# Row-norm broadcast through DRAM, later SSD decay preparation, and late-row normalisation split across FFN steps

A Trainium2 kernel in Tile, reviewed for correctness before it was run.

## The reference

~~~python
import math
import jax, jax.numpy as jnp
from jax import lax
import numpy as np
D_MODEL = 1024
BATCH = 1
SEQ = 2048
DEPTH = 1
LRU_WIDTH = D_MODEL
LRU_BLOCKS = 16
LRU_BLOCK_W = LRU_WIDTH // LRU_BLOCKS
LRU_C = 8.0
CONV_K = 4
SSD_HEAD_DIM = 64
SSD_INNER = D_MODEL
SSD_HEADS = SSD_INNER // SSD_HEAD_DIM
SSD_GROUPS = 2
SSD_HPG = SSD_HEADS // SSD_GROUPS
SSD_STATE = 128
SSD_CHUNK = 128
MIX_WIDTH = LRU_WIDTH + SSD_INNER
SPLITS = (LRU_WIDTH, LRU_WIDTH, SSD_INNER, SSD_INNER,
          SSD_GROUPS * SSD_STATE, SSD_GROUPS * SSD_STATE, SSD_HEADS)
IN_COLS = sum(SPLITS)
SSD_CONV_CH = SSD_INNER + 2 * SSD_GROUPS * SSD_STATE
D_FF = -(-8 * D_MODEL // (3 * 256)) * 256
EPS = 1e-6
kernel_name = "hymba_style_rglru_ssd_hybrid"
def rms_norm(x, w):
    xf = x.astype(jnp.float32)
    y = xf * lax.rsqrt(jnp.mean(xf * xf, axis=-1, keepdims=True) + EPS)
    return (y * w.astype(jnp.float32)).astype(x.dtype)
def causal_depthwise_conv(x, w, b):
    K = w.shape[0]
    T = x.shape[1]
    xp = jnp.pad(x, ((0, 0), (K - 1, 0), (0, 0)))
    y = b + xp[:, 0:T] * w[0]
    for k in range(1, K):
        y = y + xp[:, k:k + T] * w[k]
    return y
def rg_lru(x, w_a, b_a, w_x, b_x, lam):
    bsz, T, W = x.shape
    xf = x.astype(jnp.float32)
    xb = xf.reshape(bsz, T, LRU_BLOCKS, LRU_BLOCK_W)
    r = jax.nn.sigmoid(jnp.einsum("btki,kij->btkj", xb, w_a.astype(jnp.float32)).reshape(bsz, T, W) + b_a.astype(jnp.float32))
    i = jax.nn.sigmoid(jnp.einsum("btki,kij->btkj", xb, w_x.astype(jnp.float32)).reshape(bsz, T, W) + b_x.astype(jnp.float32))
    log_a = -LRU_C * r * jax.nn.softplus(-lam.astype(jnp.float32))
    a = jnp.exp(log_a)
    u = jnp.sqrt(-jnp.expm1(2.0 * log_a)) * (i * xf)
    def combine(left, right):
        a1, b1 = left
        a2, b2 = right
        return a1 * a2, a2 * b1 + b2
    _, h = lax.associative_scan(combine, (a, u), axis=1)
    return h.astype(x.dtype)
def segsum(a):
    L = a.shape[-1]
    cs = jnp.cumsum(a, axis=-1)
    diff = cs[..., :, None] - cs[..., None, :]
    mask = jnp.tril(jnp.ones((L, L), dtype=bool))
    return jnp.where(mask, diff, -jnp.inf)
def ssd_chunked(xs, a, Bm, Cm):
    b, t, g, e, p = xs.shape
    n = Bm.shape[-1]
    c = t // SSD_CHUNK
    xs = xs.reshape(b, c, SSD_CHUNK, g, e, p)
    Bm = Bm.reshape(b, c, SSD_CHUNK, g, n)
    Cm = Cm.reshape(b, c, SSD_CHUNK, g, n)
    a = a.reshape(b, c, SSD_CHUNK, g, e).transpose(0, 3, 4, 1, 2)
    a_cs = jnp.cumsum(a, axis=-1)
    Lmat = jnp.exp(segsum(a))
    scores = jnp.einsum("bclgn,bcsgn->bgcls", Cm, Bm)
    M = scores[:, :, None] * Lmat
    y_diag = jnp.einsum("bgecls,bcsgep->bclgep", M, xs)
    decay_states = jnp.exp(a_cs[..., -1:] - a_cs)
    states = jnp.einsum("bclgn,bgecl,bclgep->bcgepn", Bm, decay_states, xs)
    chunk_a = jnp.pad(a_cs[..., -1], ((0, 0), (0, 0), (0, 0), (1, 0)))
    decay_chunk = jnp.exp(segsum(chunk_a))
    states = jnp.concatenate([jnp.zeros_like(states[:, :1]), states], axis=1)
    prev_states = jnp.einsum("bgezc,bcgepn->bzgepn", decay_chunk, states)[:, :-1]
    y_off = jnp.einsum("bclgn,bcgepn,bgecl->bclgep", Cm, prev_states, jnp.exp(a_cs))
    return (y_diag + y_off).reshape(b, t, g, e, p)
def setup_inputs(seed: int = 0) -> dict:
    key = jax.random.key(seed)
    ks = jax.random.split(key, 24)
    f32 = jnp.float32
    L = DEPTH
    def nrm(k, shape, scale):
        return jax.random.normal(k, shape, f32) * scale
    def gain(k, shape):
        return 1.0 + 0.05 * jax.random.normal(k, shape, f32)
    x = jax.random.normal(ks[0], (BATCH, SEQ, D_MODEL), f32)
    a_init = jax.random.uniform(ks[9], (L, LRU_WIDTH), f32, 0.9, 0.999)
    s = a_init ** (1.0 / LRU_C)
    lru_lambda = jnp.log(s) - jnp.log1p(-s)
    dt0 = jnp.exp(jax.random.uniform(ks[13], (L, SSD_HEADS), f32, math.log(1e-3), math.log(1e-1)))
    ssd_dt_bias = dt0 + jnp.log(-jnp.expm1(-dt0))
    ssd_a_log = jnp.log(jax.random.uniform(ks[14], (L, SSD_HEADS), f32, 1.0, 16.0))
    return {
        "x": x,
        "pre_mix_norm": gain(ks[1], (L, D_MODEL)),
        "w_in": nrm(ks[2], (L, D_MODEL, IN_COLS), D_MODEL ** -0.5),
        "lru_conv_w": nrm(ks[3], (L, CONV_K, LRU_WIDTH), CONV_K ** -0.5),
        "lru_conv_b": nrm(ks[4], (L, LRU_WIDTH), 0.01),
        "lru_wa": nrm(ks[5], (L, LRU_BLOCKS, LRU_BLOCK_W, LRU_BLOCK_W), LRU_BLOCK_W ** -0.5),
        "lru_ba": nrm(ks[6], (L, LRU_WIDTH), 0.01),
        "lru_wx": nrm(ks[7], (L, LRU_BLOCKS, LRU_BLOCK_W, LRU_BLOCK_W), LRU_BLOCK_W ** -0.5),
        "lru_bx": nrm(ks[8], (L, LRU_WIDTH), 0.01),
        "lru_lambda": lru_lambda,
        "lru_out_norm": gain(ks[10], (L, LRU_WIDTH)),
        "ssd_conv_w": nrm(ks[11], (L, CONV_K, SSD_CONV_CH), CONV_K ** -0.5),
        "ssd_conv_b": nrm(ks[12], (L, SSD_CONV_CH), 0.01),
        "ssd_dt_bias": ssd_dt_bias,
        "ssd_a_log": ssd_a_log,
        "ssd_d": gain(ks[15], (L, SSD_HEADS)),
        "ssd_out_norm": gain(ks[16], (L, SSD_INNER)),
        "w_out": nrm(ks[17], (L, MIX_WIDTH, D_MODEL), MIX_WIDTH ** -0.5),
        "post_mix_norm": gain(ks[18], (L, D_MODEL)),
        "pre_ffn_norm": gain(ks[19], (L, D_MODEL)),
        "w_gate": nrm(ks[20], (L, D_MODEL, D_FF), D_MODEL ** -0.5),
        "w_up": nrm(ks[21], (L, D_MODEL, D_FF), D_MODEL ** -0.5),
        "w_down": nrm(ks[22], (L, D_FF, D_MODEL), D_FF ** -0.5),
        "post_ffn_norm": gain(ks[23], (L, D_MODEL)),
    }
def reference(x, pre_mix_norm, w_in, lru_conv_w, lru_conv_b, lru_wa, lru_ba, lru_wx, lru_bx,
              lru_lambda, lru_out_norm, ssd_conv_w, ssd_conv_b, ssd_dt_bias, ssd_a_log, ssd_d,
              ssd_out_norm, w_out, post_mix_norm, pre_ffn_norm, w_gate, w_up, w_down, post_ffn_norm):
    bsz, T, _ = x.shape
    offs = np.cumsum((0,) + SPLITS)
    for li in range(DEPTH):
        h = rms_norm(x, pre_mix_norm[li])
        proj = h @ w_in[li]
        lru_x = proj[..., offs[0]:offs[1]]
        lru_gate = proj[..., offs[1]:offs[2]]
        ssd_z = proj[..., offs[2]:offs[3]]
        ssd_xbc = proj[..., offs[3]:offs[6]]
        ssd_dt = proj[..., offs[6]:offs[7]]
        lx = causal_depthwise_conv(lru_x, lru_conv_w[li], lru_conv_b[li])
        lh = rg_lru(lx, lru_wa[li], lru_ba[li], lru_wx[li], lru_bx[li], lru_lambda[li])
        y_lru = rms_norm(lh * jax.nn.gelu(lru_gate), lru_out_norm[li])
        xbc = jax.nn.silu(causal_depthwise_conv(ssd_xbc, ssd_conv_w[li], ssd_conv_b[li]))
        sx = xbc[..., :SSD_INNER].astype(jnp.float32).reshape(bsz, T, SSD_GROUPS, SSD_HPG, SSD_HEAD_DIM)
        sB = xbc[..., SSD_INNER:SSD_INNER + SSD_GROUPS * SSD_STATE].astype(jnp.float32).reshape(bsz, T, SSD_GROUPS, SSD_STATE)
        sC = xbc[..., SSD_INNER + SSD_GROUPS * SSD_STATE:].astype(jnp.float32).reshape(bsz, T, SSD_GROUPS, SSD_STATE)
        dt = jax.nn.softplus(ssd_dt.astype(jnp.float32) + ssd_dt_bias[li].astype(jnp.float32))
        dt = dt.reshape(bsz, T, SSD_GROUPS, SSD_HPG)
        A = -jnp.exp(ssd_a_log[li].astype(jnp.float32)).reshape(SSD_GROUPS, SSD_HPG)
        y = ssd_chunked(sx * dt[..., None], dt * A, sB, sC)
        y = y + ssd_d[li].astype(jnp.float32).reshape(SSD_GROUPS, SSD_HPG)[..., None] * sx
        y = y.reshape(bsz, T, SSD_INNER).astype(x.dtype)
        y_ssd = rms_norm(y * jax.nn.silu(ssd_z), ssd_out_norm[li])
        mix = jnp.concatenate([y_lru, y_ssd], axis=-1) @ w_out[li]
        x = x + rms_norm(mix, post_mix_norm[li])
        h = rms_norm(x, pre_ffn_norm[li])
        f = (jax.nn.silu(h @ w_gate[li]) * (h @ w_up[li])) @ w_down[li]
        x = x + rms_norm(f, post_ffn_norm[li])
    return x
_drawn_inputs = setup_inputs
def setup_inputs(seed=0):
    import zlib
    import numpy as np
    out = dict(_drawn_inputs(seed))
    spreads = {}
    factors = {'lru_ba': 8.0, 'lru_bx': 8.0, 'ssd_conv_b': 6.925, 'ssd_d': 5.554}
    for name, (base, spread) in spreads.items():
        noise = np.random.default_rng([zlib.crc32(name.encode()), seed]).standard_normal(out[name].shape)
        drawn = base * np.exp(spread * noise) if base else spread * noise
        out[name] = __import__('jax').numpy.asarray(drawn.astype(out[name].dtype))
    for name, factor in factors.items():
        out[name] = (out[name] * factor).astype(out[name].dtype)
    return out
~~~

## The kernel before

This version passed the check below.

Parts that the change does not touch are left out, as marked.

~~~python
from contextlib import ExitStack
import concourse.bass as bass
import concourse.tile as tile
from concourse import mybir
from concourse.masks import make_identity, make_upper_triangular
from concourse._compat import with_exitstack
F32 = mybir.dt.float32
F32R = mybir.dt.float32r
AF = mybir.ActivationFunctionType
ALU = mybir.AluOpType
PSUM = bass.MemoryType.PSUM
DRAM = bass.MemoryType.DRAM
P = 128
T = 2048
D = 1024
KD = D // P
TB = 1024
NB = T // TB
HB = 512
NC = TB // P
NH = 16
FF = 2816
NF = FF // P
EPS = 1e-6
NT4 = 9
HQ = 60
WARM = 24
WS = ((0, 2, 2, 0, 0, 0, 0, 0), (0, 2, 2, 1, 1, 1, 0, 0))
KF = NF // 2
SITES = (1, 1, 0, 1)
T_LX, T_LG, T_Z, T_X, T_B, T_C, T_DT = 0, 8, 16, 24, 32, 34, 36
PK = {}
_o = 0
for _n, _w in (("g_pre", 8), ("lcw", 32), ("lcb", 8), ("ba", 8), ("bx", 8), ("lam", 8), ("lon", 8),
               ("scw", 48), ("scb", 12), ("sd", 8), ("son", 8), ("g_ffn", 8)):
    PK[_n] = (_o, _w)
    _o += _w
NPK = _o
@with_exitstack
def hybrid_layer(ctx: ExitStack, tc: tile.TileContext, x, xT, w_in, w_dt, pack, heads, rows, wa, wx, w_out, w_gu, w_dn, out):
    nc = tc.nc
    v, a, te, g, sy = nc.vector, nc.scalar, nc.tensor, nc.gpsimd, nc.sync
    const = ctx.enter_context(tc.tile_pool(name="const", bufs=1))
    small = ctx.enter_context(tc.tile_pool(name="small", bufs=2))
    rawp = ctx.enter_context(tc.tile_pool(name="rawp", bufs=4))
    splp = ctx.enter_context(tc.tile_pool(name="splp", bufs=4))
    hxs = ctx.enter_context(ExitStack())
    hxp = hxs.enter_context(tc.tile_pool(name="hxp", bufs=32))
    dram = ctx.enter_context(tc.tile_pool(name="dram", bufs=1, space=DRAM))
    g_dr = dram.tile([NC * NB, P, 16, P], F32, name="g_dr")
    x1_dr = dram.tile([T, D], F32, name="x1_dr")
    acc_dr = dram.tile([P, TB], F32, name="acc_dr")
    cs_dr = dram.tile([NB, NH, TB], F32, name="cs_dr")
    h_dr = [[dram.tile([P, 4, HB], F32, name=f"h_dr{b}_{o}") for o in range(7)] for b in range(NB)]
    f_dr = [[dram.tile([P, KF, HB], F32, name=f"f_dr{b}_{o}") for o in range(7)] for b in range(NB)]
    t_dr = [dram.tile([P, KF, HB], F32, name=f"t_dr{o}") for o in range(4)]
    pk = const.tile([P, NPK], F32, name="pk")
    def par(n, i=0, w=None):
        o, full = PK[n]
        return pk[:, o + i:o + i + (w or 1)]
    hd = const.tile([P, 2 * NH], F32, name="hd")
    lam = const.tile([P, 8], F32, name="lam")
    a.dma_start(out=pk, in_=pack)
    ident = const.tile([P, P], F32, name="ident")
    make_identity(nc, ident)
    ones = const.tile([P, P], F32, name="ones")
    v.memset(ones, 1.0)
    warm = const.tile([P, 1], F32, name="warm")
    a.activation(out=warm, in_=ones[:, 0:1], func=AF.Sqrt)
    r12 = const.tile([P, 2, NC * NB], F32, name="r12")
    def rstd_of(ss, out, n, more=EPS):
        s = small.tile([P, 8], F32, name="rs_s")[:, :n]
        y = small.tile([P, 8], F32, name="rs_y")[:, :n]
        t = small.tile([P, 8], F32, name="rs_t")[:, :n]
        vv = small.tile([P, 8], F32, name="rs_v")[:, :n]
        v.tensor_scalar(out=vv, in0=ss, scalar1=1.0 / D, scalar2=more, op0=ALU.mult, op1=ALU.add)
        a.activation(out=s, in_=vv, func=AF.Sqrt)
        v.reciprocal(out=y, in_=s)
# ... lines 79 to 82 left out
    def softplus_small(pool, xin, out, shape):
        t = [pool.tile(shape, F32, name=f"sp{i}") for i in range(4)]
# ... lines 85 to 98 left out
    def rms_of(acc, r):
        ps = pq.tile([P, NC, P], F32, name="pq")
        for c in range(NC):
            te.matmul(ps[:, c, 0:1], lhsT=acc[:, c * P:(c + 1) * P], rhs=ones[:, 0:1], start=True, stop=True)
        st = small.tile([P, NC], F32, name="ss_t")
        v.tensor_copy(out=st, in_=ps[:, :, 0])
        rstd_of(st, r, NC)
    def sumsq(b, j, acc):
        rms_of(acc, r12[:, j, b * NC:(b + 1) * NC])
    def raw_tile():
        return rawp.tile([P, D], F32, name="raw")
    def split(raw, w=D):
        hi = splp.tile([P, D], F32R, name="s_hi")[:, :w]
        lo = splp.tile([P, D], F32R, name="s_lo")[:, :w]
        a.copy(out=hi, in_=raw)
        v.tensor_sub(out=lo, in0=raw, in1=hi.bitcast(F32))
        return hi, lo
    def mm3(o, wh, wl, hi, lo, start, stop):
        te.matmul(o, lhsT=wh, rhs=hi, start=start, stop=False)
        te.matmul(o, lhsT=wh, rhs=lo, start=False, stop=False)
        te.matmul(o, lhsT=wl, rhs=hi, start=False, stop=stop)
    def bc(ap, shape):
        return ap.broadcast_to(shape)
    mp = ctx.enter_context(ExitStack())
    pp = mp.enter_context(tc.tile_pool(name="pp", bufs=2, space=PSUM))
    pq = mp.enter_context(tc.tile_pool(name="pq", bufs=2, space=PSUM))
    def load_xT(tiles, b, hh, k2):
        t0 = b * TB + hh * HB
        sy.dma_start(out=tiles[k2], in_=xT[2 * k2:2 * k2 + 2, :, t0:t0 + HB].rearrange("k p t -> p k t"))
    def spread(r, lo, n, tmp):
        dg = tmp.rearrange("p (c t) -> p c t", t=P)[:, 0:n]
        v.tensor_tensor(out=dg, in0=bc(ident[:, None, :], [P, n, P]), in1=bc(r[:, lo:lo + n, None], [P, n, P]), op=ALU.mult)
        ps = pq.tile([P, TB], F32, name="pq")
        for h in range(n // 4):
            te.matmul(ps[:, h * HB:(h + 1) * HB], lhsT=ones, rhs=tmp[:, h * HB:(h + 1) * HB], start=True, stop=True)
        return ps
    def build_hT(hT, xt, hh, gain=False):
        for k in range(KD):
            z = xt[k // 2][:, k % 2]
            hi = hxp.tile([P, HB], F32R, name="hx")
            lo = hxp.tile([P, HB], F32R, name="hx")
            if gain:
                a.activation(out=hi, in_=z, func=AF.Copy, scale=par("g_pre", k))
                v.scalar_tensor_tensor(out=lo, in0=z, scalar=par("g_pre", k), in1=hi.bitcast(F32),
                                       op0=ALU.mult, op1=ALU.subtract)
            else:
                a.copy(out=hi, in_=z)
                v.tensor_sub(out=lo, in0=z, in1=hi.bitcast(F32))
            hT[k, hh] = (hi, lo)
    def half_product(ps, w, hT, hh, ks=range(KD)):
        wh, wl = w
        o = ps[:, hh * HB:(hh + 1) * HB]
        for k in ks:
            c = slice(k * P, (k + 1) * P)
            if wl is None:
                te.matmul(o, lhsT=wh[:, c], rhs=hT[k, hh][0], start=(k == 0), stop=False)
                te.matmul(o, lhsT=wh[:, c], rhs=hT[k, hh][1], start=False, stop=(k == KD - 1))
            else:
                mm3(o, wh[:, c], wl[:, c], *hT[k, hh], k == 0, k == KD - 1)
    def col_product(ps, w, hT, hook=None):
        for hh in range(2):
            if hh and hook:
                hook()
            half_product(ps, w, hT, hh)
    class Stream:
        def __init__(self, order, load, ahead):
# ... lines 165 to 175 left out
    def load_in(idx):
        raw = raw_tile()
        if idx != T_DT:
            sy.dma_start(out=raw, in_=w_in[idx])
            return split(raw)
        sy.dma_start(out=raw[:, 0:2 * NH * KD].rearrange("p (k c) -> p k c", c=2 * NH), in_=w_dt)
        r3 = raw[:, 0:2 * NH * KD].rearrange("p (k c) -> p k c", c=2 * NH)
        hi = splp.tile([P, D], F32R, name="s_hi")
        h3 = hi.rearrange("p (k c) -> p k c", c=P)
# ... lines 185 to 196 left out
    def load_wo(pool, k):
# ... lines 198 to 201 left out
        for dd in range(2):
            ds_ = slice(dd * HB, (dd + 1) * HB)
            if k < 8:
                hi, lo = (hxp.tile([P, HB], F32R, name="hx") for _ in range(2))
            else:
                hi, lo = (pool.tile([P, HB], F32R, name="wob", bufs=24 if k < 14 else 8) for _ in range(2))
# ... lines 208 to 212 left out
    def half(gs, j, hook=None):
        ps = (pp, pq)[j].tile([P, D], F32, name=("pp", "pq")[j])
# ... lines 215 to 223 left out
    with ExitStack() as fr:
        fc = fr.enter_context(tc.tile_pool(name="fc", bufs=1, reuse_waits="tile"))
        tl = fr.enter_context(tc.tile_pool(name="tl", bufs=1, reuse_waits="tile"))
        tp = fr.enter_context(tc.tile_pool(name="tp", bufs=1, reuse_waits="tile"))
        tri = fc.tile([P, P], F32, name="tri")
# ... lines 229 to 237 left out
        def t4(shape=(P, TB)):
# ... lines 239 to 241 left out
            t = tl.tile([P, TB], F32, name="t4", bufs=NT4)[:, :w]
# ... lines 243 to 247 left out
        def wide(name):
            return tp.tile([P, 2, NC, P], F32, name=name, bufs=2)
        def conv(ps, hidx, cw, cb, outname, bufs=2, scaled=False):
            xr = tp.tile([P, TB + 4], F32, name="xr", bufs=2)
            v.tensor_copy(out=xr[:, 0:3], in_=halo[:, hidx, :])
            y = tp.tile([P, TB], F32, name=outname, bufs=bufs)
# ... lines 254 to 270 left out
        def spill(gt, kt, b):
            a.dma_start(out=g_dr[b * NC:(b + 1) * NC, :, kt, :].rearrange("c p t -> p c t"),
                        in_=gt.rearrange("p (c t) -> p c t", t=P))
        def accum(gt, sq, acc, first):
            if first:
                a.activation(out=acc, in_=gt, func=AF.Square)
# ... lines 277 to 286 left out
        def lru_proj(b, i, hT, hook=None):
            site(0)
            px = pp.tile([P, TB], F32, name="pp")
            wx = ws.next(T_LX + i)
            if hook:
                pg = pp.tile([P, TB], F32, name="pp")
# ... lines 293 to 304 left out
            else:
                pg = pp.tile([P, TB], F32, name="pp")
# ... lines 307 to 309 left out
        def gates(b, bd):
# ... lines 311 to 319 left out
            for q, z in enumerate(("Bt", "SM")):
                lo = tp.tile([P, 4, 2, P], F32R, name=z, bufs=1)
# ... lines 322 to 325 left out
        def lru_mix(b, i, lx, gl, acc, bdl):
            th = []
            lh, ll = (tl.tile([P, TB], F32R, name="t4", bufs=NT4) for _ in range(2))
# ... lines 329 to 331 left out
            for j in range(2):
                pr = pq.tile([P, TB], F32, name="pq")
# ... lines 334 to 353 left out
            spill(gl, i, b)
            accum(gl, th[0], acc, i == 0)
            if i == 7:
                if b + 1 < NB:
                    yield
                    sumsq(b, 0, acc)
                else:
                    a.dma_start(out=acc_dr, in_=acc)
        def ssd_dt(b, hT, pd=None):
            if pd is None:
                pd = pp.tile([P, TB], F32, name="pp")
                col_product(pd, ws.next(T_DT), hT)
            dr = tp.tile([P, NC, P], F32, name="Bt", bufs=1).rearrange("p c l -> p (c l)")
            a.copy(out=dr, in_=pd)
            return dr
        def ssd_dt2(b, dr):
            pt = pq.tile([P, NC, P], F32, name="pq")
            for c in range(NC):
                te.transpose(pt[:, c, :], dr[:, c * P:(c + 1) * P], ident)
            sh = [P, NC, NH]
            dtx = tp.tile(sh, F32, name="dtx")
            dt = tp.tile(sh, F32, name="dt")
            if b == 0:
                rb = bc(rtok[:, 0, :, None], sh)
                v.tensor_tensor(out=dtx, in0=pt[:, :, NH:2 * NH], in1=rb, op=ALU.mult)
                v.tensor_tensor(out=dt, in0=pt[:, :, 0:NH], in1=rb, op=ALU.mult)
                v.tensor_tensor(out=dtx, in0=dtx, in1=bc(hd[:, None, 0:NH], sh), op=ALU.add)
                v.tensor_tensor(out=dtx, in0=dt, in1=dtx, op=ALU.add)
            else:
                v.tensor_tensor(out=dtx, in0=pt[:, :, NH:2 * NH], in1=bc(hd[:, None, 0:NH], sh), op=ALU.add)
                v.tensor_tensor(out=dtx, in0=pt[:, :, 0:NH], in1=dtx, op=ALU.add)
            softplus_small(tp, dtx, dt, sh)
            v.tensor_tensor(out=dtx, in0=dt, in1=bc(amat[:, None, :], sh), op=ALU.mult)
            return dt, dtx
        def ssd_dt3(b, dt, dta):
            sh = [P, NC, NH]
            fl = "p c h -> p (c h)"
            pc = pq.tile([P, 2, 512], F32, name="pq")
            te.matmul(pc[:, 0, 0:P], lhsT=tri, rhs=dta.rearrange(fl), start=True, stop=True)
            te.matmul(pc[:, 1, 0:P], lhsT=ones, rhs=dta.rearrange(fl), start=True, stop=True)
            pr = pq.tile([P, TB], F32, name="pq")
            for c in range(NC):
                te.matmul(pr[0:NH, c * P:(c + 1) * P], lhsT=dta[:, c, :], rhs=tri, start=True, stop=True)
            cr = tp.tile([P, NC, P], F32, name="Bt", bufs=1).rearrange("p c l -> p (c l)")[0:NH, :]
            v.tensor_copy(out=cr, in_=pr[0:NH, :])
            sy.dma_start(out=cs_dr[b], in_=cr)
            cs = tp.tile(sh, F32, name="cs")
            a.copy(out=cs.rearrange(fl), in_=pc[:, 0, 0:P])
            ed = tp.tile(sh, F32, name="ed")
            v.tensor_tensor(out=ed.rearrange(fl), in0=pc[:, 1, 0:P], in1=cs.rearrange(fl), op=ALU.subtract)
            a.activation(out=ed, in_=ed, func=AF.Exp)
            aet = tp.tile([P, NH, NC], F32, name="aet")
            a.activation(out=aet, in_=pc[:, 1, 0:P].rearrange("p (c h) -> p h c", h=NH), func=AF.Exp)
            return dt, cs, ed, aet
        def ssd_group(b, gi, hT, between, done=None):
# ... lines 409 to 411 left out
            else:
                pb = pp.tile([P, TB], F32, name="pp")
                col_product(pb, ws.next(T_B + gi), hT)
            site(1)
            B = conv(pb, 8 + 8 + gi, lambda k: par("scw", 4 * (8 + gi) + k), par("scb", 8 + gi), "lx", scaled=b == 0)
            a.activation(out=B, in_=B, func=AF.Silu)
            between()
            if not done:
                pcx = pp.tile([P, TB], F32, name="pp")
                col_product(pcx, ws.next(T_C + gi), hT, lambda: site(2))
            site(3)
            C = conv(pcx, 8 + 10 + gi, lambda k: par("scw", 4 * (10 + gi) + k), par("scb", 10 + gi), "Cc", bufs=1, scaled=b == 0)
            a.activation(out=C, in_=C, func=AF.Silu)
            return B, C
        def ssd_group2(B, C):
            pt = pq.tile([P, NC, P], F32, name="pq")
            for c in range(NC):
                te.transpose(pt[:, c, :], B[:, c * P:(c + 1) * P], ident)
            Bt = tp.tile([P, NC, P], F32, name="Bt", bufs=1)
            a.copy(out=Bt, in_=pt)
            psc = pq.tile([P, NC, P], F32, name="pq")
            for c in range(NC):
                s = slice(c * P, (c + 1) * P)
                te.matmul(psc[:, c, :], lhsT=B[:, s], rhs=C[:, s], start=True, stop=True)
            SM = tp.tile([P, NC, P], F32, name="SM", bufs=1)
            v.tensor_tensor(out=SM, in0=psc, in1=bc(tri[:, None, :], [P, NC, P]), op=ALU.mult)
            return C, Bt, SM
        def ssd_proj(b, xi, hT):
            site(0)
            px = pp.tile([P, TB], F32, name="pp")
            col_product(px, ws.next(T_X + xi), hT)
            site(1)
            xc = conv(px, 8 + xi, lambda k: par("scw", 4 * xi + k), par("scb", xi), "lx", scaled=b == 0)
            a.activation(out=xc, in_=xc, func=AF.Silu)
            pz = pp.tile([P, TB], F32, name="pp")
            col_product(pz, ws.next(T_Z + xi), hT, lambda: site(2))
            site(3)
            return xc, gate_of(pz, AF.Silu, b == 0)
        def ssd_mix(b, xi, xc, sz, dts, grp, acc):
# ... lines 451 to 453 left out
            L = wide("L")
            for j in range(2):
                sy.dma_start(out=L[:, j].rearrange("p c l -> p (c l)"), in_=cs_dr[b, h0 + j].partition_broadcast(P))
            pt = pq.tile([P, NC, 2, 64], F32, name="pq")
# ... lines 458 to 472 left out
            pst = pq.tile([P, NC, P], F32, name="pq")
            for c in range(NC):
                te.matmul(pst[:, c, :], lhsT=Bt[:, c, :], rhs=xe[:, c].rearrange("p j d -> p (j d)"), start=True, stop=True)
            U = t4((P, NC, P))
            for c in range(NC):
                for j in range(2):
                    q = slice(64 * j, 64 * j + 64)
                    v.scalar_tensor_tensor(out=U[:, c, q], in0=(sc[:, xi, q] if c == 0 else U[:, c - 1, q]),
                                           scalar=aet[:, h0 + j, c:c + 1], in1=pst[:, c, q],
                                           op0=ALU.mult, op1=ALU.add)
            v.tensor_tensor(out=L, in0=L, in1=bc(SM[:, None, :, :], [P, 2, NC, P]), op=ALU.mult)
            yield
            po = pq.tile([P, NC, P], F32, name="pq")
            for c in range(NC):
                te.matmul(po[:, c, :], lhsT=(sc[:, xi, :] if c == 0 else U[:, c - 1, :]),
                          rhs=C[:, c * P:(c + 1) * P], start=True, stop=True)
            if b + 1 < NB:
                a.copy(out=sc[:, xi, :], in_=U[:, NC - 1, :])
            v.tensor_tensor(out=er, in0=po.rearrange("p c l -> p (c l)"), in1=er, op=ALU.mult)
            v.scalar_tensor_tensor(out=xc, in0=xc, scalar=par("sd", xi), in1=er, op0=ALU.mult, op1=ALU.add)
            py = pq.tile([P, NC, P], F32, name="pq")
            for c in range(NC):
                for j in range(2):
                    te.matmul(py[64 * j:64 * j + 64, c, :], lhsT=xd[:, c, j, :], rhs=L[:, j, c, :], start=True, stop=True)
            v.tensor_tensor(out=xc, in0=py.rearrange("p c l -> p (c l)"), in1=xc, op=ALU.add)
            v.tensor_mul(out=sz, in0=xc, in1=sz)
            spill(sz, 8 + xi, b)
            accum(sz, xe.rearrange("p c j d -> p (c j d)"), acc, xi == 0)
        def rows_wide():
            return [w.rearrange("p j c l -> p j (c l)")[:, j] for w in (wide("L"), wide("L")) for j in range(2)]
        def wdn_sums(k):
            qs, tt = wide("L").rearrange("p j c l -> p (j c l)"), wide("L").rearrange("p j c l -> p (j c l)")
            for q in range(4):
                sy.dma_start(out=qs[:, q * HB:(q + 1) * HB], in_=w_dn[q, :, k, :])
            b11, b12, b21, b22 = (qs[:, q * HB:(q + 1) * HB] for q in range(4))
            t1, t2, t3, t4_ = (tt[:, q * HB:(q + 1) * HB] for q in range(4))
# ... lines 509 to 512 left out
            for o, z in enumerate((t1, t2, t3, t4_)):
                a.dma_start(out=t_dr[o][:, k, :], in_=z)
        def normed(ts, b, hh):
            xt = pairs(ts)
            for k2 in range(4):
                load_xT(xt, b, hh, k2)
            ps = spread(rtok[:, b], 4 * hh, 4, t4())
            for k in range(KD):
                z = xt[k // 2][:, k % 2]
                v.scalar_tensor_tensor(out=z, in0=z, scalar=par("g_pre", k), in1=ps[:, 0:HB], op0=ALU.mult, op1=ALU.mult)
            return xt
        def pairs(ts):
            return [t.rearrange("p (k t) -> p k t", t=HB) for t in ts]
        hT = {}
        rsb = fc.tile([P, TB], F32, name="rsb")
        rtok = fc.tile([P, NB, NC], F32, name="rtok")
        halo = fc.tile([P, 20, 3], F32, name="halo")
        v.memset(halo, 0.0)
        hc = fc.tile([P, 8], F32, name="hc")
        v.memset(hc, 0.0)
        sc = fc.tile([P, 8, P], F32, name="sc")
        v.memset(sc, 0.0)
        warmup = pq.tile([P, TB], F32, name="pq")
        with tc.high_priority(offset=HQ):
            for n in range(WARM):
                te.matmul(warmup[:, n % 8 * P:(n % 8 + 1) * P], lhsT=ones, rhs=ones, start=True, stop=True)
        xa, xb = pairs([t4() for _ in range(4)]), pairs(rows_wide())
        for k2 in range(4):
            load_xT(xa, 0, 0, k2)
            if k2 < 3:
                ws.fill(k2 + 1)
        for k2 in range(4):
            load_xT(xb, 0, 1, k2)
        sy.dma_start(out=hd, in_=heads.partition_broadcast(P))
        sy.dma_start(out=lam, in_=pack[:, PK["lam"][0]:PK["lam"][0] + 8])
        acc = tl.tile([P, TB], F32, name="acc", bufs=1)
        firsts = [pp.tile([P, TB], F32, name="pp"), pp.tile([P, TB], F32, name="pp"), pq.tile([P, TB], F32, name="pq")]
        w3 = [ws.ready.pop(n) for n in range(3)]
        ws.used = 3
        for hh, xt in enumerate((xa, xb)):
            build_hT(hT, xt, hh, True)
            for k in range(KD):
                for ps, w in zip(firsts, w3):
                    half_product(ps, w, hT, hh, [k])
            ah = acc[:, hh * HB:(hh + 1) * HB]
            for k2 in range(4):
                sq = tp.tile([P, TB], F32, name="lx", bufs=2)
                a.activation(out=sq, in_=xt[k2].rearrange("p k t -> p (k t)"), func=AF.Square)
                if k2 == 0:
                    v.tensor_add(out=ah, in0=sq[:, 0:HB], in1=sq[:, HB:])
                else:
                    v.tensor_add(out=ah, in0=ah, in1=sq[:, 0:HB])
                    v.tensor_add(out=ah, in0=ah, in1=sq[:, HB:])
        rms_of(acc, rtok[:, 0])
        a.copy(out=rsb, in_=spread(rtok[:, 0], 0, NC, t4()))
        ss = small.tile([P, 8], F32, name="h_ss")
        for hh in range(2):
            for i, xr in enumerate([t4() for _ in range(4)]):
                r0 = TB + hh * HB + i * P
                sy.dma_start(out=xr, in_=x[r0:r0 + P, :])
                a.activation(out=xr, in_=xr, func=AF.Square, accum_out=ss[:, 4 * hh + i:4 * hh + i + 1])
        rstd_of(ss, rtok[:, 1], NC)
        amat = fc.tile([P, NH], F32, name="amat")
        a.activation(out=amat, in_=hd[:, NH:2 * NH], func=AF.Exp)
        v.tensor_scalar(out=amat, in0=amat, scalar1=-1.0, scalar2=None, op0=ALU.mult)
        wk = 0
        for b in range(NB):
            dr = ssd_dt(b, hT, None if b else firsts[0])
            acc = None
            for gi in range(2):
                dtq = []
                def between():
                    if gi == 0:
                        dtq.extend(ssd_dt2(b, dr))
                BC = ssd_group(b, gi, hT, between, None if b or gi else firsts[1:])
                if gi == 0:
                    dts = ssd_dt3(b, *dtq)
                    acc = tl.tile([P, TB], F32, name="acc", bufs=1)
                grp = ssd_group2(*BC)
                for i in range(4):
                    xs = ssd_proj(b, 4 * gi + i, hT)
                    stages.append(ssd_mix(b, 4 * gi + i, *xs, dts, grp, acc))
            if b == 0:
                bd = fc.tile([P, 8, 2, P], F32R, name="bd")
                hb = fc.tile([P, 16], F32, name="hb")
                v.tensor_scalar(out=hb, in0=par("ba", 0, 16), scalar1=0.5, scalar2=None, op0=ALU.mult)
                c2 = fc.tile([P, 8], F32, name="c2")
                nl = fc.tile([P, 8], F32, name="nl")
# ... lines 601 to 604 left out
            for i in range(8):
                hook = None
                if i == 7:
                    if b + 1 < NB:
                        def hook():
                            with tc.high_priority(offset=HQ):
                                build_hT(nhT, xa, 0)
                    else:
                        def hook():
                            wo.extend(load_wo(None, k) for k in range(4))
                if b + 1 < NB and i == 4:
                    xa = normed(rows_wide(), b + 1, 0)
                if b + 1 < NB and i == 6:
                    xb = [tp.tile([P, TB], F32, name="Cc", bufs=1), t4(), raw_tile()]
                    xb.append(tp.tile([P, NC, P], F32, name="Bt", bufs=1).rearrange("p c l -> p (c l)"))
                    xb = normed(xb, b + 1, 1)
                if b + 1 == NB and i == 7:
                    gq.append(load_g(tiles[0]))
                if b + 1 < NB and i == 7:
                    ws.fill(4)
                xs = lru_proj(b, i, hT, hook)
                if i == 7:
                    if b + 1 < NB:
                        with tc.high_priority(offset=HQ):
                            build_hT(nhT, xb, 1)
# ... lines 630 to 632 left out
                if i == 0:
                    bdl = gates(b, bd)
                    sumsq(b, 1, acc)
                    acc = tl.tile([P, TB], F32, name="acc", bufs=1)
                for _ in range(WS[b][i]):
                    wdn_sums(wk)
                    wk += 1
                stages.append(lru_mix(b, i, *xs, acc, bdl))
            hT = nhT
            if b + 1 == NB:
                firsts = {n: half(gq[n], 0) for n in range(2)}
                while stages:
                    site(3)
    def build_op(b, o, halloc, ralloc=raw_tile):
        res = []
        for j in range(2):
# ... lines 649 to 656 left out
    def load_gu(f, salloc, halloc, lalloc):
# ... lines 658 to 661 left out
        S = salloc()
# ... lines 663 to 676 left out
    def hx_tile():
        return hxp.tile([P, HB], F32R, name="hx")
    with ExitStack() as orr:
        oc = orr.enter_context(tc.tile_pool(name="oc", bufs=1, reuse_waits="tile"))
        ow1 = orr.enter_context(tc.tile_pool(name="ow1", bufs=1, reuse_waits="tile"))
        ow2 = orr.enter_context(tc.tile_pool(name="ow2", bufs=1, reuse_waits="tile"))
        pmw = oc.tile([P, D], F32, name="pmw")
        sy.dma_start(out=pmw, in_=rows[0].partition_broadcast(P))
        gpf = oc.tile([P, D], F32, name="gpf")
# ... lines 686 to 688 left out
        def turned(b, i, j, xnt):
            ps = pq.tile([P, KD, P], F32, name="pq")
            for k in range(KD):
                te.transpose(ps[:, k, :], xnt[:, k * P:(k + 1) * P], ident)
            xT = oc.tile([P, KD, P], F32, name="xT", bufs=2)
# ... lines 694 to 697 left out
            else:
                x0, x1 = xn.pop(i), xT
                tt = oc.tile([P, 4, 4, P], F32, name="S")
# ... lines 701 to 708 left out
        def staged():
            stage[0] += 1
            return raw_tile() if stage[0] % 3 else oc.tile([P, D], F32, name="ob")
        for n, t in enumerate(tiles):
            gs = gq.pop(0)
            if n == len(tiles) - 2:
# ... lines 715 to 719 left out
                pre = load_gu(forder[0], lambda: oc.tile([P, 4, HB], F32, name="S"),
                              lambda: splp.tile([P, D], F32R, name="s_hi"), lambda: splp.tile([P, D], F32R, name="s_lo"))
# ... lines 722 to 724 left out
            if n == 4:
                acc = raw_tile()
                sy.dma_start(out=acc, in_=acc_dr)
                sumsq(NB - 1, 0, acc)
            if n + 2 < len(tiles):
                gq.append(load_g(tiles[n + 2]))
            xnt = oc.tile([P, D], F32, name="xn", bufs=2)
            sy.dma_start(out=xnt, in_=x[t * P:(t + 1) * P, :])
            mx = oc.tile([P, D], F32, name="mx", bufs=2)
            a.activation(out=mx, in_=pss[0], func=AF.Copy, scale=r12[:, 0, t:t + 1])
            v.scalar_tensor_tensor(out=mx, in0=pss[1], scalar=r12[:, 1, t:t + 1], in1=mx, op0=ALU.mult, op1=ALU.add)
            junk = oc.tile([P, D], F32, name="ob")
            ss = small.tile([P, 2], F32, name="o_ss")
            rs = small.tile([P, 2], F32, name="o_rs")
            a.activation(out=junk, in_=mx, func=AF.Square, accum_out=ss[:, 0:1])
            rstd_of(ss[:, 0:1], rs[:, 0:1], 1)
            v.scalar_tensor_tensor(out=mx, in0=mx, scalar=rs[:, 0:1], in1=pmw, op0=ALU.mult, op1=ALU.mult)
            v.tensor_add(out=mx, in0=mx, in1=xnt)
            a.dma_start(out=x1_dr[t * P:(t + 1) * P, :], in_=mx)
            b, i, j = t // NC, t % 4, (t % NC) // 4
            if b + 1 < NB or i < 3:
                a.activation(out=junk, in_=mx, func=AF.Square, accum_out=ss[:, 1:2])
                rstd_of(ss[:, 1:2], rs[:, 1:2], 1)
                v.scalar_tensor_tensor(out=xnt, in0=mx, scalar=rs[:, 1:2], in1=gpf, op0=ALU.mult, op1=ALU.mult)
                turn.append(lambda b=b, i=i, j=j, xnt=xnt: turned(b, i, j, xnt))
    mp.close()
    pf = ctx.enter_context(tc.tile_pool(name="pf", bufs=8, space=PSUM, reuse_waits="tile"))
    def bank():
        return pf.tile([P, HB], F32, name="pf")
    with ExitStack() as fa:
        fo = fa.enter_context(tc.tile_pool(name="fo", bufs=1, reuse_waits="tile"))
        fs = fa.enter_context(tc.tile_pool(name="fs", bufs=1, reuse_waits="tile"))
        fx = fa.enter_context(tc.tile_pool(name="fx", bufs=1, reuse_waits="tile"))
        fh = fa.enter_context(tc.tile_pool(name="fh", bufs=1, reuse_waits="tile"))
        def load_next(f):
            return load_gu(f, lambda: fs.tile([P, 4, HB], F32, name="S"),
                           lambda: fo.tile([P, HB], F32R, name="a22h", bufs=2),
                           lambda: fo.tile([P, HB], F32R, name="a22l", bufs=2))
        forders = [forder, forder[::-1]]
        ws = Stream(forder + forder[::-1][1:], load_next, 0)
        ws.ready[0], ws.pos = pre, 1
        def hy_tile():
            return fh.tile([P, HB], F32R, name="hy", bufs=24)
        def op_tile(m):
            return hx_tile if m < 4 else hy_tile
        half0 = []
        def late_rows(j, res):
            r = raw_tile()
            t0 = (NB - 1) * TB + j * HB + 3 * P
            sy.dma_start(out=r, in_=x1_dr[t0:t0 + P, :])
            ss = small.tile([P, 2], F32, name="o_ss")
            rs = small.tile([P, 2], F32, name="o_rs")
            for q in range(2):
                a.activation(out=res(), in_=r[:, q * HB:(q + 1) * HB], func=AF.Square, accum_out=ss[:, q:q + 1])
            v.tensor_add(out=ss[:, 0:1], in0=ss[:, 0:1], in1=ss[:, 1:2])
            rstd_of(ss[:, 0:1], rs[:, 0:1], 1)
            v.tensor_scalar(out=r, in0=r, scalar1=rs[:, 0:1], scalar2=None, op0=ALU.mult)
            xs = []
            for q in range(2):
                ps = bank()
                for k in range(4):
                    te.transpose(ps[:, k * P:(k + 1) * P], r[:, q * HB + k * P:q * HB + (k + 1) * P], ident)
                xs.append(res())
                for k in range(4):
                    c = slice(k * P, (k + 1) * P)
                    a.activation(out=xs[-1][:, c], in_=ps[:, c], func=AF.Copy, scale=par("g_ffn", 4 * q + k))
            put = [(B11, xs[0]), (B21, xs[1])] if j == 0 else [(B22, xs[1])]
            if j == 0:
                half0.extend(xs)
            else:
                (x0, x2), (x1, x3) = half0, xs
                t1, t2, t3, t4_ = (res() for _ in range(4))
                v.tensor_sub(out=t1, in0=x1, in1=x0)
                v.tensor_sub(out=t2, in0=x3, in1=t1)
# ... lines 799 to 801 left out
            for o, z in put:
                a.dma_start(out=h_dr[NB - 1][o][:, :, 3 * P:], in_=z.rearrange("p (k c) -> p k c", c=P))
        for b in range(NB):
            if b == 0:
# ... lines 806 to 810 left out
            for fi, f in enumerate(forders[b]):
                if b == 0 or fi:
                    wq = ws.next(f)
                nxt = b + 1 < NB and fi == NF - 1
                def build_next(m):
                    if b == 0 and fi == 0 and B21 <= m <= T3:
                        ops[m + 3] = build_op(0, m + 3, op_tile(m + 3))
                    if nxt:
# ... lines 819 to 825 left out
                    return ps
                def tmp():
                    pool, name = ((fx, "ft"), (fo, "fu"))[fi % 2]
                    return pool.tile([P, HB], F32, name=name, bufs=5)
                def res():
                    return fo.tile([P, HB], F32, name="fo", bufs=12)
                if b + 1 < NB and 3 <= fi < 5:
                    late_rows(fi - 3, res)
                p1 = prod(B11)
                m1, c11, u2, u3, c22 = (tmp() for _ in range(5))
                f0, f1 = res(), res()
                a.copy(out=m1, in_=p1)
                p2 = prod(B21)
                build_next(B11)
# ... lines 840 to 868 left out
                else:
                    (a11, a21), (a12, a22) = (held.pop(k), (f0, f1))[::1 if f >= KF else -1]
                    s1, s2, s3, s4 = (res() for _ in range(4))
                    v.tensor_add(out=s1, in0=a21, in1=a22)
                    v.tensor_sub(out=s2, in0=s1, in1=a11)
# ... lines 874 to 878 left out
    with ExitStack() as fb:
        fd = fb.enter_context(tc.tile_pool(name="fd", bufs=1, reuse_waits="tile"))
        fy = fb.enter_context(tc.tile_pool(name="fy", bufs=1, reuse_waits="tile"))
        pfw = fy.tile([P, D], F32, name="pfw")
        a.dma_start(out=pfw, in_=rows[1].partition_broadcast(P))
        bsrc = [w_dn[0], w_dn[2], t_dr[1], t_dr[2], t_dr[0], t_dr[3], w_dn[3]]
        def ssplit(src, k, n, shared=False):
# ... lines 886 to 889 left out
            r = fd.tile([P, D], F32, name="draw", bufs=5)[:, :n * HB]
            sy.dma_start(out=r.rearrange("p (k c) -> p k c", c=HB), in_=src[:, k:k + n, :])
            hi = fd.tile([P, D], F32R, name="d_hi", bufs=8)[:, :n * HB]
            lo = fd.tile([P, D], F32R, name="d_lo", bufs=8)[:, :n * HB]
# ... lines 894 to 896 left out
        NT = 4 * NB
# ... lines 898 to 932 left out
        def square_mul(y, t, e, room=None):
            junk = fy.tile([P, HB], F32, name="fjunk", bufs=1)
            ss = fy.tile([P, 1], F32, name="f_ss", bufs=4)
# ... lines 936 to 938 left out
        def first_half(y, t, e):
            m = fy.tile([P, 1], F32, name="f_ms", bufs=NT)
# ... lines 941 to 945 left out
        def load_x1(j, t):
            xt = fy.tile([P, D], F32, name="fx1", bufs=4)
            sy.dma_start(out=xt, in_=x1_dr[rows_of(j, t), :])
            return xt
        def second_half(ys, t, j, e, m, xt, room=None):
            rs = fy.tile([P, 1], F32, name="f_rs", bufs=2)
# ... lines 952 to 958 left out
        m1, u2, u3, c22 = (fy.tile([P, NT, HB], F32, name=z) for z in ("m1", "u2", "u3", "c22"))
# ... lines 960 to 970 left out
        for t in range(NT):
            p4 = fy.tile([P, D], F32, name="fx1", bufs=4)[:, :HB]
# ... lines 973 to 1000 left out
def kernel(**inputs):
# ... lines 1002 to 1030 left out
    args = [nc.dram_tensor(k, z.shape, mybir.dt.from_np(z.dtype), kind="ExternalInput").ap() for k, z in arrays.items()]
    args.append(nc.dram_tensor("out_dram", (T, D), F32, kind="ExternalOutput").ap())
# ... lines 1033 to 1037 left out
~~~

## The change

The per-token norm factors are no longer spread over partitions by a diagonal build and a ones-matmul. They are transposed once into an 8 by 128 row block, stored in a small DRAM tile, and read back with a partition-broadcast DMA, which relieves VectorE, TensorE and PSUM. The SSD decay preparation `ssd_dt3` moves behind the first projection of group 0, with its row staged in a `t4` tile because `Bt` is by then occupied. In the FFN, the late rows are normalised one step before they are transposed, so TensorE does not wait on that chain.

~~~diff
--- before.py
+++ after.py
@@ -51,8 +51,9 @@
     x1_dr = dram.tile([T, D], F32, name="x1_dr")
     acc_dr = dram.tile([P, TB], F32, name="acc_dr")
     cs_dr = dram.tile([NB, NH, TB], F32, name="cs_dr")
     h_dr = [[dram.tile([P, 4, HB], F32, name=f"h_dr{b}_{o}") for o in range(7)] for b in range(NB)]
+    r_dr = dram.tile([NB, NC, P], F32, name="r_dr")
     f_dr = [[dram.tile([P, KF, HB], F32, name=f"f_dr{b}_{o}") for o in range(7)] for b in range(NB)]
     t_dr = [dram.tile([P, KF, HB], F32, name=f"t_dr{o}") for o in range(4)]
     pk = const.tile([P, NPK], F32, name="pk")
     def par(n, i=0, w=None):
@@ -124,15 +125,16 @@
     pq = mp.enter_context(tc.tile_pool(name="pq", bufs=2, space=PSUM))
     def load_xT(tiles, b, hh, k2):
         t0 = b * TB + hh * HB
         sy.dma_start(out=tiles[k2], in_=xT[2 * k2:2 * k2 + 2, :, t0:t0 + HB].rearrange("k p t -> p k t"))
-    def spread(r, lo, n, tmp):
-        dg = tmp.rearrange("p (c t) -> p c t", t=P)[:, 0:n]
-        v.tensor_tensor(out=dg, in0=bc(ident[:, None, :], [P, n, P]), in1=bc(r[:, lo:lo + n, None], [P, n, P]), op=ALU.mult)
-        ps = pq.tile([P, TB], F32, name="pq")
-        for h in range(n // 4):
-            te.matmul(ps[:, h * HB:(h + 1) * HB], lhsT=ones, rhs=tmp[:, h * HB:(h + 1) * HB], start=True, stop=True)
-        return ps
+    def put_norm(b, row_tile):
+        ps = pq.tile([P, NC, P], F32, name="pq")
+        te.transpose(ps[0:NC, 0, :], rtok[:, b, :], ident)
+        row = row_tile()[0:NC, :]
+        v.tensor_copy(out=row, in_=ps[0:NC, 0, :])
+        sy.dma_start(out=r_dr[b], in_=row)
+    def get_norm(out, b, lo, n):
+        sy.dma_start(out=out, in_=r_dr[b, lo:lo + n].rearrange("c t -> (c t)").partition_broadcast(P))
     def build_hT(hT, xt, hh, gain=False):
         for k in range(KD):
             z = xt[k // 2][:, k % 2]
             hi = hxp.tile([P, HB], F32R, name="hx")
@@ -393,9 +395,9 @@
             te.matmul(pc[:, 1, 0:P], lhsT=ones, rhs=dta.rearrange(fl), start=True, stop=True)
             pr = pq.tile([P, TB], F32, name="pq")
             for c in range(NC):
                 te.matmul(pr[0:NH, c * P:(c + 1) * P], lhsT=dta[:, c, :], rhs=tri, start=True, stop=True)
-            cr = tp.tile([P, NC, P], F32, name="Bt", bufs=1).rearrange("p c l -> p (c l)")[0:NH, :]
+            cr = t4()[0:NH, :]
             v.tensor_copy(out=cr, in_=pr[0:NH, :])
             sy.dma_start(out=cs_dr[b], in_=cr)
             cs = tp.tile(sh, F32, name="cs")
             a.copy(out=cs.rearrange(fl), in_=pc[:, 0, 0:P])
@@ -515,12 +517,13 @@
         def normed(ts, b, hh):
             xt = pairs(ts)
             for k2 in range(4):
                 load_xT(xt, b, hh, k2)
-            ps = spread(rtok[:, b], 4 * hh, 4, t4())
+            rw = t4()[:, 0:HB]
+            get_norm(rw, b, 4 * hh, 4)
             for k in range(KD):
                 z = xt[k // 2][:, k % 2]
-                v.scalar_tensor_tensor(out=z, in0=z, scalar=par("g_pre", k), in1=ps[:, 0:HB], op0=ALU.mult, op1=ALU.mult)
+                v.scalar_tensor_tensor(out=z, in0=z, scalar=par("g_pre", k), in1=rw, op0=ALU.mult, op1=ALU.mult)
             return xt
         def pairs(ts):
             return [t.rearrange("p (k t) -> p k t", t=HB) for t in ts]
         hT = {}
@@ -563,16 +566,18 @@
                 else:
                     v.tensor_add(out=ah, in0=ah, in1=sq[:, 0:HB])
                     v.tensor_add(out=ah, in0=ah, in1=sq[:, HB:])
         rms_of(acc, rtok[:, 0])
-        a.copy(out=rsb, in_=spread(rtok[:, 0], 0, NC, t4()))
+        put_norm(0, lambda: tp.tile([P, P], F32, name="r_row", bufs=1))
+        get_norm(rsb, 0, 0, NC)
         ss = small.tile([P, 8], F32, name="h_ss")
         for hh in range(2):
             for i, xr in enumerate([t4() for _ in range(4)]):
                 r0 = TB + hh * HB + i * P
                 sy.dma_start(out=xr, in_=x[r0:r0 + P, :])
                 a.activation(out=xr, in_=xr, func=AF.Square, accum_out=ss[:, 4 * hh + i:4 * hh + i + 1])
         rstd_of(ss, rtok[:, 1], NC)
+        put_norm(1, lambda: tp.tile([P, P], F32, name="r_row", bufs=1))
         amat = fc.tile([P, NH], F32, name="amat")
         a.activation(out=amat, in_=hd[:, NH:2 * NH], func=AF.Exp)
         v.tensor_scalar(out=amat, in0=amat, scalar1=-1.0, scalar2=None, op0=ALU.mult)
         wk = 0
@@ -584,14 +589,14 @@
                 def between():
                     if gi == 0:
                         dtq.extend(ssd_dt2(b, dr))
                 BC = ssd_group(b, gi, hT, between, None if b or gi else firsts[1:])
-                if gi == 0:
-                    dts = ssd_dt3(b, *dtq)
-                    acc = tl.tile([P, TB], F32, name="acc", bufs=1)
                 grp = ssd_group2(*BC)
                 for i in range(4):
                     xs = ssd_proj(b, 4 * gi + i, hT)
+                    if gi + i == 0:
+                        dts = ssd_dt3(b, *dtq)
+                        acc = tl.tile([P, TB], F32, name="acc", bufs=1)
                     stages.append(ssd_mix(b, 4 * gi + i, *xs, dts, grp, acc))
             if b == 0:
                 bd = fc.tile([P, 8, 2, P], F32R, name="bd")
                 hb = fc.tile([P, 16], F32, name="hb")
@@ -767,24 +772,27 @@
             return fh.tile([P, HB], F32R, name="hy", bufs=24)
         def op_tile(m):
             return hx_tile if m < 4 else hy_tile
         half0 = []
-        def late_rows(j, res):
-            r = raw_tile()
+        def late_norm(j, res):
+            r = [res() for _ in range(2)]
             t0 = (NB - 1) * TB + j * HB + 3 * P
-            sy.dma_start(out=r, in_=x1_dr[t0:t0 + P, :])
             ss = small.tile([P, 2], F32, name="o_ss")
             rs = small.tile([P, 2], F32, name="o_rs")
             for q in range(2):
-                a.activation(out=res(), in_=r[:, q * HB:(q + 1) * HB], func=AF.Square, accum_out=ss[:, q:q + 1])
+                sy.dma_start(out=r[q], in_=x1_dr[t0:t0 + P, q * HB:(q + 1) * HB])
+                a.activation(out=res(), in_=r[q], func=AF.Square, accum_out=ss[:, q:q + 1])
             v.tensor_add(out=ss[:, 0:1], in0=ss[:, 0:1], in1=ss[:, 1:2])
             rstd_of(ss[:, 0:1], rs[:, 0:1], 1)
-            v.tensor_scalar(out=r, in0=r, scalar1=rs[:, 0:1], scalar2=None, op0=ALU.mult)
+            for q in range(2):
+                v.tensor_scalar(out=r[q], in0=r[q], scalar1=rs[:, 0:1], scalar2=None, op0=ALU.mult)
+            return r
+        def late_rows(j, r, res):
             xs = []
             for q in range(2):
                 ps = bank()
                 for k in range(4):
-                    te.transpose(ps[:, k * P:(k + 1) * P], r[:, q * HB + k * P:q * HB + (k + 1) * P], ident)
+                    te.transpose(ps[:, k * P:(k + 1) * P], r[q][:, k * P:(k + 1) * P], ident)
                 xs.append(res())
                 for k in range(4):
                     c = slice(k * P, (k + 1) * P)
                     a.activation(out=xs[-1][:, c], in_=ps[:, c], func=AF.Copy, scale=par("g_ffn", 4 * q + k))
@@ -828,10 +836,12 @@
                     pool, name = ((fx, "ft"), (fo, "fu"))[fi % 2]
                     return pool.tile([P, HB], F32, name=name, bufs=5)
                 def res():
                     return fo.tile([P, HB], F32, name="fo", bufs=12)
-                if b + 1 < NB and 3 <= fi < 5:
-                    late_rows(fi - 3, res)
+                if b + 1 < NB and fi in (3, 5):
+                    late = late_norm((fi - 3) // 2, res)
+                if b + 1 < NB and fi in (4, 6):
+                    late_rows((fi - 4) // 2, late, res)
                 p1 = prod(B11)
                 m1, c11, u2, u3, c22 = (tmp() for _ in range(5))
                 f0, f1 = res(), res()
                 a.copy(out=m1, in_=p1)
~~~

## The check

The check is the build for the chip, then a run in the instruction-level simulator with its race detector on. The run must end, and the outputs must be finite and agree with the reference within bounds. The ways it can end:

A. it passes
B. a data race: two accesses to the same memory (SBUF, PSUM or DRAM) that nothing orders, a PSUM bank conflict among them
C. a semaphore race: a wait that different increments can meet, or an increment or clear that is not ordered with a wait and can change what the wait sees
D. deadlock or hang: instructions wait on each other for ever, whether the build finds the cycle, the simulator stops, or the run times out
E. NaN or inf turns up in an output or on the way
F. wrong values: finite, but they differ from the reference by more than the check allows
G. a read of memory that was never written or still holds another tile's data, or an access out of bounds
H. the build refuses the kernel: no space, an operand or instruction that the hardware rules do not allow, or a check of the builder such as low-precision accumulation
I. the chip stops the program with an error

## The review, before the run

**FFN `fo` slots (12), the tightest count.** `late_norm` now keeps two `res()` tiles from one `fi` to the next, and `half0` lives from `fi` 4 to 6.
- `fi` 3: held pair 2, `r` 2, `f0`/`f1` 2 and `s1`..`s4` 4 make 10.
- `fi` 4: `r` 2 and `xs` 2; `r` then dies. `half0` 2 and the new held pair 2 remain.
- `fi` 5, early: held 2, `half0` 2, `r` 2 and one junk make 7.
- `fi` 5, late: held 2, `half0` 2, `r` 2, `f` 2 and `s` 4 make exactly 12.
- `fi` 6: `half0` 2, `r` 2 and `xs` 2; then `r` dies and `t1`..`t4_` bring it to 8.

It fits with nothing spare, provided the elided combine lines take no further `res()`. Pairs must be adjacent in `forder`, since 11 held pairs could never have fitted before. Slots come from a free pool rather than a strict ring: in the old code a ring would have given `t1` the slot of its own input `x0`. So 12 live tiles can be scheduled.

**`t4` slots (9).** `cr = t4()[0:NH, :]` is new. In block 1, the leftover `lru_mix` gets three steps in `ssd_group` (sites 0, 1 and 3). With three segments, counting the extra `yield` before `sumsq`, it is finished when `ssd_dt3` runs. Only the gate `sz` and `cr` are then live. In `normed`, `rw` takes the place of the old `t4()` temporary and dies after eight multiplies, before any further `t4` allocation.

**`Bt`, one slot.** `ssd_group2` now writes its long-lived `Bt` before `ssd_dt3`. Leaving `cr` on `Bt` would have locked up; the move to `t4` closes this. `dr` is read in `ssd_dt2`, before `ssd_group2`.

**`acc`, `dts`, `dtq`.** `if gi + i == 0` runs before the first `ssd_mix` generator is made. The old `acc` is read by `sumsq` at an earlier site, and the later allocation only helps.

**PSUM `pq`, two slots.** `firsts[2]` holds one during both `put_norm` calls; each needs one other and frees it at the `tensor_copy`. In `ssd_dt3`, `pc` and `pr` take both with no stage holding one.

**`r_dr` ordering.** `sy.dma_start(out=r_dr[b], in_=row)` precedes each `get_norm` in program order. `r_dr` is a tracked DRAM tile with the same write-then-broadcast pattern as `cs_dr`. The Trainium skill's "DMA: Bandwidth & Descriptors" says that sharing a queue does not order dependent DMAs; here the tracked dependency supplies the wait. Halves 0 and 1 are both written before they are read.

**Layout.** By the Trainium skill's "TensorE: Matmul & The Clock Gate", a transpose gives `in.T @ identity`. `rtok[:, b, :]`, [128, 8], therefore becomes [8, 128] in `ps[0:NC, 0, :]`. Flattening `c t` gives column `c*128+t`, which is what `spread` produced. `lo=4*hh, n=4` gives 512 columns for `rw`, and `n=NC` gives 1024 for `rsb`. No unwritten PSUM is read.

**SBUF space.** The front phase counts from the visible code to about 225,344 bytes per partition, and `r_row` adds 512. The full 224 KiB is 229,376. The old kernel already exceeded 208 KiB, so the scratch carveout is evidently reduced or absent. About 3.5 KB should remain, less anything in elided lines.

**`late_rows`.** `r[q][:, k * P:(k + 1) * P]` matches the two half-row loads. Both variance halves are summed before `rstd_of`. The `h_dr` writes at `fi` 4 and 6 come well before the next block's operands are built at the last `fi`.

**Numerics.** Transpose and copy should preserve the factors; the arithmetic is unchanged.

Least trusted: the `fo` count at `fi` 5, then the SBUF margin.

A 85%, B 2%, C 1%, D 5%, E 1%, F 2%, G 1%, H 3%, I 0%.
Forecast: A.

## The result

The version passed the check.

## An earlier try

An earlier version of this change deadlocked:

~~~text
DeadlockException: Deadlock detected!
Tile Bt_742 (needed by I-743, InstTensorCopy from kernel.py::400) is waiting for a slot of tag 'Bt' (without tag= or offset=, a tile's tag is its name) of pool 'tp' (bufs=1); all of that tag's slots are held by Bt_582.
Tile xr_1478 (needed by I-1479, InstTensorCopy from kernel.py::254) is waiting for a slot of tag 'xr' (without tag= or offset=, a tile's tag is its name) of pool 'tp' (bufs=2); all of that tag's slots are held by xr_1064, xr_1271.
Tile pq_923 (needed by I-924, InstMatmult from kernel.py::489) is waiting for a slot of tag 'pq' (without tag= or offset=, a tile's tag is its name) of pool 'pq' (bufs=2); all of that tag's slots are held by pq_733, pq_831.
Tile lx_1066 (needed by I-1068, InstActivation from kernel.py::261) is waiting for a slot of tag 'lx' (without tag= or offset=, a tile's tag is its name) of pool 'tp' (bufs=2); all of that tag's slots are held by lx_664, lx_860.
Tile pp_1189 (needed by I-1196, InstMatmult from kernel.py::118) is waiting for a slot of tag 'pp' (without tag= or offset=, a tile's tag is its name) of pool 'pp' (bufs=2); all of that tag's slots are held by pp_1074, pp_868.
[cut]
~~~

From that version to this one:

~~~diff
--- before.py
+++ after.py
@@ -390,19 +390,19 @@
         def ssd_dt3(b, dt, dta):
             sh = [P, NC, NH]
             fl = "p c h -> p (c h)"
             pc = pq.tile([P, 2, 512], F32, name="pq")
             te.matmul(pc[:, 0, 0:P], lhsT=tri, rhs=dta.rearrange(fl), start=True, stop=True)
             te.matmul(pc[:, 1, 0:P], lhsT=ones, rhs=dta.rearrange(fl), start=True, stop=True)
             pr = pq.tile([P, TB], F32, name="pq")
             for c in range(NC):
                 te.matmul(pr[0:NH, c * P:(c + 1) * P], lhsT=dta[:, c, :], rhs=tri, start=True, stop=True)
-            cr = tp.tile([P, NC, P], F32, name="Bt", bufs=1).rearrange("p c l -> p (c l)")[0:NH, :]
+            cr = t4()[0:NH, :]
             v.tensor_copy(out=cr, in_=pr[0:NH, :])
             sy.dma_start(out=cs_dr[b], in_=cr)
             cs = tp.tile(sh, F32, name="cs")
             a.copy(out=cs.rearrange(fl), in_=pc[:, 0, 0:P])
             ed = tp.tile(sh, F32, name="ed")
             v.tensor_tensor(out=ed.rearrange(fl), in0=pc[:, 1, 0:P], in1=cs.rearrange(fl), op=ALU.subtract)
             a.activation(out=ed, in_=ed, func=AF.Exp)
             aet = tp.tile([P, NH, NC], F32, name="aet")
             a.activation(out=aet, in_=pc[:, 1, 0:P].rearrange("p (c h) -> p h c", h=NH), func=AF.Exp)
~~~

## Why

**The order of `Bt`, decided by the earlier try.** The earlier try and this version differ in one line. There, `cr` was the single-slot `tp` tile named `Bt`. Here it is `cr = t4()[0:NH, :]`.

The change had moved `ssd_dt3` behind `grp = ssd_group2(*BC)` and the first `ssd_proj`. In code order the holder, Bt_582, comes first: it is the `Bt` that `ssd_group2` fills. The waiter, Bt_742, comes later: it is `cr`, first written at kernel.py line 400 by `v.tensor_copy(out=cr, in_=pr[0:NH, :])`.

Bt_582 is released only after its last reader. Its readers include `te.matmul(pst[:, c, :], lhsT=Bt[:, c, :], ...)` in all four mixes of the group, and the code writes these after the copy.

**How the cycle closed.** The numbers identify `pr`. Tile 733, eight matmuls 734 to 741, tile 742 and copy 743 match `pr`, its loop over `NC`, `cr` and the copy. So pq_733 is `pr`, and it keeps a PSUM slot until the copy runs.

By line count, the waiter at kernel.py line 489 is the matmul into `po`. Tiles of one tag are first written in code order, so later mixes could not take a `pq` slot for their `pst` ahead of `po`. The copy waited for Bt_582, whose remaining readers stood behind `po`. `po` waited for pq_733 (the other slot was held by pq_831), and pq_733 waited for the copy. The `L` loads from `cs_dr` also depend on that copy. With `cr` on `t4`, the edge from the copy to Bt_582 is gone, and the version passes.

**`dts` and `acc`.** `if gi + i == 0` stands before `stages.append(ssd_mix(...))`. With the test after the append, block 0 would already use `dts` before anything in the printed code assigns it, and Python would stop there; this was not run.

**The norm row.** `put_norm` turns `rtok[:, b, :]`, [128, 8], into [8, 128], and `sy.dma_start(out=r_dr[b], in_=row)` stores it. `get_norm` flattens `c t`, so token `c*128+t` is at column `c*128+t`. The call `get_norm(rw, b, 4 * hh, 4)` gives the matching 512 columns. A 0 in place of `4 * hh` would leave every shape as it is and scale the second half by the first half's factors; not run. The store and the load are ordered by the tracked tile `r_dr`, and the race detector reported nothing.

**The late rows.** `late_norm` at `fi` 3 and 5 precedes `late_rows` at 4 and 6. `late` is used up before it is replaced. Both halves' sums are added before `rstd_of`, so splitting the row does not split its norm.

**Not settled.** How many of the nine `t4` and twelve `fo` slots are live at the worst point depends partly on lines left out. The pass shows that they suffice, not by what margin. By the numbers pq_831 fits the `pst` before that `po`: eight matmuls, `U`, sixteen updates and the multiply into `L` fill 832 to 857, and the next `conv` then has its `xr` at 858 and its `lx` at 860. Why its readers had not run is not shown by the printed code. Whether the change saves time is not shown.

## On a chip

No chip run is shown. The route through `r_dr` rests on the wait between its store and its load, because the Trainium skill's "DMA: Bandwidth & Descriptors" says that issuing both from the same queue does not order the load's read after the store's write. Whether the DRAM round trip beats the old ones-matmul on hardware is also open.

## The review in hindsight

The forecast of A was right. The step that decided it was the `Bt` paragraph: "Leaving `cr` on `Bt` would have locked up; the move to `t4` closes this." The earlier try shows exactly that lock-up, and the one-line difference confirms the cure.

The paragraph gave only the early write of the long-lived tile as its reason. It did not follow `pr` in `pq`, which holds one of the two slots that `po` waits for in the tool's report.

Two statements were firmer than their support. The `t4` paragraph says the leftover `lru_mix` "is finished when `ssd_dt3` runs", and the `pq` paragraph says "with no stage holding one". Both depend on where the generators yield, and part of those bodies is left out. The pass agrees with the outcome but does not verify those counts. The `fo` count was properly marked as conditional.

## What to carry to other kernels

When a step is moved later in a kernel, list every single-slot tag it borrows and check whether a longer-lived tile of that tag is now written before it. If that tile's remaining readers come after the moved step, or wait for slots the step still holds, the build can deadlock. Follow the step's PSUM inputs too: here an uncopied `pr` kept one of two `pq` slots and helped to close the cycle.
